# A change to a kernel

A Trainium2 kernel in Tile. Each change is traced through the code before it is run; then its result is given, and at the end why.

## The inputs

From the reference program:

~~~python
D_MODEL = 1024
BATCH = 1
SEQ = 2048
DEPTH = 1
DEC_BATCH = 1
DEC_SEQ = 32
PAST_LEN = 256
CHUNK = 64
N_PREV_CHUNKS = 8
BAND_CHUNKS = N_PREV_CHUNKS + 1
MIX_WIDTH = D_MODEL
A_WIDTH = MIX_WIDTH // 2
A_HEAD_DIM = 64
A_HEADS = A_WIDTH // A_HEAD_DIM
MAX_REL = 128
N_REL = 2 * MAX_REL + 1
B_WIDTH = MIX_WIDTH - A_WIDTH
B_HEAD_DIM = 64
B_HEADS = B_WIDTH // (2 * B_HEAD_DIM)
B_V_DIM = 2 * B_HEAD_DIM
ROPE_THETA = 500000.0
ROPE_DIM = B_HEAD_DIM // 4
EPS = 1e-6
Q_BLOCK = 128
IN_COLS = 4 * A_WIDTH + 4 * B_WIDTH
IN_SPLITS = tuple(int(v) for v in np.cumsum([A_WIDTH] * 4 + [B_WIDTH] * 4)[:-1])
kernel_name = "hybrid_chunkband_diffattn_stream_step"
_drawn_inputs = setup_inputs
def setup_inputs(seed: int = 0) -> dict:
    key = jax.random.key(seed)
    ks = jax.random.split(key, 17)
    a_keep = min(N_PREV_CHUNKS * CHUNK, PAST_LEN)
    nrm = lambda k, shape, sc: jax.random.normal(k, shape, jnp.float32) * sc
    return {
        'x_prompt': nrm(ks[0], (BATCH, SEQ, D_MODEL), 1.0),
        'x_sample': nrm(ks[1], (DEC_BATCH, DEC_SEQ, D_MODEL), 1.0),
        'cache_a_k': nrm(ks[2], (DEPTH, DEC_BATCH, a_keep, A_HEADS, A_HEAD_DIM), 1.0),
        'cache_a_v': nrm(ks[3], (DEPTH, DEC_BATCH, a_keep, A_HEADS, A_HEAD_DIM), 1.0),
        'cache_b_k': nrm(ks[4], (DEPTH, DEC_BATCH, PAST_LEN, B_HEADS, 2, B_HEAD_DIM), 1.0),
        'cache_b_v': nrm(ks[5], (DEPTH, DEC_BATCH, PAST_LEN, B_HEADS, B_V_DIM), 1.0),
        'norm_gain': 1.0 + nrm(ks[6], (DEPTH, D_MODEL), 0.05),
        'w_in': nrm(ks[7], (DEPTH, D_MODEL, IN_COLS), D_MODEL ** -0.5),
        'w_out': nrm(ks[8], (DEPTH, MIX_WIDTH, D_MODEL), MIX_WIDTH ** -0.5),
        'rel_bias': nrm(ks[9], (DEPTH, A_HEADS, N_REL), 0.1),
        'lambda_q1': nrm(ks[10], (DEPTH, B_HEAD_DIM), 0.1),
        'lambda_k1': nrm(ks[11], (DEPTH, B_HEAD_DIM), 0.1),
        'lambda_q2': nrm(ks[12], (DEPTH, B_HEAD_DIM), 0.1),
        'lambda_k2': nrm(ks[13], (DEPTH, B_HEAD_DIM), 0.1),
        'subln_gain': 1.0 + nrm(ks[14], (DEPTH, B_V_DIM), 0.05),
        'final_gain': 1.0 + nrm(ks[15], (D_MODEL,), 0.05),
    }
def setup_inputs(seed=0):
    import zlib
    import numpy as np
    out = dict(_drawn_inputs(seed))
    spreads = {}
    factors = {'rel_bias': 21.615, 'lambda_q1': 8.0, 'subln_gain': 3.574, 'lambda_q2': 3.622}
    for name, (base, spread) in spreads.items():
        noise = np.random.default_rng([zlib.crc32(name.encode()), seed]).standard_normal(out[name].shape)
        drawn = base * np.exp(spread * noise) if base else spread * noise
        out[name] = __import__('jax').numpy.asarray(drawn.astype(out[name].dtype))
    for name, factor in factors.items():
        out[name] = (out[name] * factor).astype(out[name].dtype)
    return out
~~~

## The kernel

This version passes the check below.

~~~python
from contextlib import ExitStack, contextmanager
import concourse.bass as bass
import concourse.tile as tile
from concourse import mybir
from concourse.masks import make_identity
from concourse._compat import with_exitstack
F32 = mybir.dt.float32
F32R = mybir.dt.float32r
AF = mybir.ActivationFunctionType
ALU = mybir.AluOpType
AX = mybir.AxisListType
P = 128
D = 1024
SEQ = 2048
NS = 32
PAST = 256
KT = D // P
NT = SEQ // P
NCH = NT // 2
EPS = 1e-6
LAMBDA_INIT = 0.2
NEG = -1.0e30
BAND = 640
SK = PAST + NS
@with_exitstack
def hybrid_step(
    ctx: ExitStack,
    tc: tile.TileContext,
    x_p: bass.AP,
    x_t: bass.AP,
    x_s: bass.AP,
    cak: bass.AP,
    cav: bass.AP,
    cbk: bass.AP,
    cbv: bass.AP,
    norm_gain: bass.AP,
    w_in: bass.AP,
    w_out: bass.AP,
    bias_p: bass.AP,
    bias_s: bass.AP,
    lams: bass.AP,
    subln: bass.AP,
    final_gain: bass.AP,
    rope_c: bass.AP,
    rope_s: bass.AP,
    y_p: bass.AP,
    y_s: bass.AP,
    akp: bass.AP,
    avp: bass.AP,
    bkp: bass.AP,
    bvp: bass.AP,
    aks: bass.AP,
    avs: bass.AP,
    bks: bass.AP,
    bvs: bass.AP,
):
    nc = tc.nc
    PE, DVE, ACT, POOL, SP = nc.tensor, nc.vector, nc.scalar, nc.gpsimd, nc.sync
    x_pv = x_p.rearrange("b s d -> (b s) d")
    x_sv = x_s.rearrange("b s d -> (b s) d")
    y_pv = y_p.rearrange("b s d -> (b s) d")
    y_sv = y_s.rearrange("b s d -> (b s) d")
    cakv = cak.rearrange("l b s h e -> (l b s) (h e)")
    cavv = cav.rearrange("l b s h e -> (l b s) (h e)")
    cbkv = cbk.rearrange("l b s h m e -> (l b s) (h m e)")
    cbvv = cbv.rearrange("l b s h e -> (l b s) (h e)")
    akpv = akp.rearrange("l b s h e -> (l b s) (h e)")
    avpv = avp.rearrange("l b s h e -> (l b s) (h e)")
    bkpv = bkp.rearrange("l b s h m e -> (l b s) (h m e)")
    bvpv = bvp.rearrange("l b s h e -> (l b s) (h e)")
    aksv = aks.rearrange("l b s h e -> (l b s) (h e)")
    avsv = avs.rearrange("l b s h e -> (l b s) (h e)")
    bksv = bks.rearrange("l b s h m e -> (l b s) (h m e)")
    bvsv = bvs.rearrange("l b s h e -> (l b s) (h e)")
    const = ctx.enter_context(tc.tile_pool(name="const", bufs=1))
    pool = ctx.enter_context(tc.tile_pool(name="work", bufs=2))
    psum = ctx.enter_context(tc.tile_pool(name="ps", bufs=1, space=bass.MemoryType.PSUM))
    dram = ctx.enter_context(tc.tile_pool(name="scratch", bufs=1, space=bass.MemoryType.DRAM))
    @contextmanager
    def ahead(n):
        tc.cur_priority -= n
        yield
        tc.cur_priority += n
    def e_tile(name):
        return pool.tile([P, 512], F32, name=name, tag="e", bufs=16)
    def row_tiles(name):
        return [e_tile(name + "0"), e_tile(name + "1")]
    def st_tile(name, n, bufs=4):
        return pool.tile([P, n], F32, name=name, tag=name, bufs=bufs)
    def s_psum():
        return psum.tile([P, 512], F32, name="s_ps", tag="s", bufs=3)
    def t_psum():
        return psum.tile([P, 512], F32, name="t_ps", tag="t", bufs=2)
    def o_psum():
        return psum.tile([P, 512], F32, name="o_ps", tag="o", bufs=1)
    def z_psum():
        return psum.tile([P, 512], F32, name="z_ps", tag="z", bufs=2)
    ACT.preload_act_table_set("natural_log_exp_and_others")
    ident = const.tile([P, P], F32, name="ident")
    make_identity(nc, ident)
    onesd = const.tile([P, P], F32, name="onesd")
    DVE.memset(onesd, 1.0 / P)
    eps_t = const.tile([P, 1], F32, name="eps_t")
    DVE.memset(eps_t, EPS)
    one_t = const.tile([P, 1], F32, name="one_t")
    DVE.memset(one_t, 1.0)
    ropec = const.tile([P, NT + 1, 16], F32, name="ropec")
    ropes = const.tile([P, NT + 1, 16], F32, name="ropes")
    gcol = const.tile([P, 1], F32, name="gcol")
    nlam = const.tile([P, 1], F32, name="nlam")
    hTs = const.tile([P, KT, 2 * NS], F32R, name="hTs")
    oTs = const.tile([P, KT, 2 * NS], F32R, name="oTs")
    qh = [const.tile([P, 2, 256], F32R, name=f"qh{i}") for i in range(2)]
    ql = [const.tile([P, 2, 256], F32R, name=f"ql{i}") for i in range(2)]
    for t in ql:
        POOL.memset(t[64:128, 0, :].bitcast(F32), 0.0)
        POOL.memset(t[0:64, 1, :].bitcast(F32), 0.0)
    rsd = const.tile([P, NT], F32, name="rsd")
    lamc = const.tile([2 * NS, 1], F32, name="lamc")
    DVE.memset(lamc, 1.0)
    qzs = const.tile([P, 2, NS], F32, name="qzs")
    POOL.memset(qzs, 0.0)
    hT_d = [dram.tile([P, 2, KT, 256], F32R, name=f"hTd{t}", tag=f"hTd{t}") for t in range(NCH)]
    rs_d = [dram.tile([1, 256], F32, name=f"rsd{t}", tag=f"rsd{t}") for t in range(NCH)]
    oT_d = [dram.tile([P, 2, KT, 256], F32R, name=f"oTd{t}", tag=f"oTd{t}") for t in range(NCH)]
    def dma_here(**kw):
        tc.keep_in_program_order(SP.dma_start(**kw))
    def small_loads():
        dma_here(out=ropec, in_=rope_c)
        dma_here(out=ropes, in_=rope_s)
        dma_here(out=gcol, in_=subln)
        DVE.tensor_scalar(gcol, gcol, 1.0 - LAMBDA_INIT, 0.0, ALU.mult, ALU.add)
        lt = e_tile("lt")
        lv = lt[:, 0:256].rearrange("p (a e) -> p a e", a=4)
        dma_here(out=lt[:, 0:256], in_=lams.broadcast_to([P, 256]))
        lp = lt[:, 256:384].rearrange("p (a e) -> p a e", a=2)
        DVE.tensor_tensor(lp, lv[:, 0:4:2, :], lv[:, 1:4:2, :], ALU.mult)
        ls = st_tile("ls", 2, 1)
        DVE.tensor_reduce(ls, lp, AX.X, ALU.add)
        le = st_tile("le", 2, 1)
        ACT.activation(le, ls, AF.Exp)
        DVE.scalar_tensor_tensor(nlam, le[:, 1:2], LAMBDA_INIT, le[:, 0:1], ALU.subtract, ALU.subtract)
        ACT.copy(out=lamc[NS:2 * NS], in_=nlam[NS:2 * NS])
    def raw_w(wsrc, k, ea):
        raw = pool.tile([P, BAND], F32, name="wraw", tag="ea", bufs=4)[:, 0:512] if ea else e_tile("wraw")
        SP.dma_start(out=raw, in_=wsrc[k])
        return raw
    def load_w(wsrc, cur_b, gain=None, tags=(("w", 10),) * KT, raws=None):
        his, los = [], []
        for k in range(KT):
            raw = raw_w(wsrc, k, cur_b) if raws is None else raws[k]
            tag, bufs = tags[k]
            w = pool.tile([P, 2, 512], F32R, name="w", tag=tag, bufs=bufs)
            hi, lo = w[:, 0, :], w[:, 1, :]
            g = 1.0 if gain is None else gain[:, k:k + 1]
            if raws is not None:
                ACT.activation(hi, raw, AF.Copy, scale=g)
                DVE.scalar_tensor_tensor(lo, raw, g, hi.bitcast(F32), ALU.mult, ALU.subtract)
            elif cur_b and gain is not None and k % 2 == 0:
                ACT.activation(hi, raw, AF.Copy, scale=g)
                POOL.tensor_scalar(raw, raw, g, 0.0, ALU.mult, ALU.add)
                POOL.tensor_tensor(lo, raw, hi.bitcast(F32), ALU.subtract)
            else:
                POOL.tensor_scalar(hi, raw, g, 0.0, ALU.mult, ALU.add)
                DVE.scalar_tensor_tensor(lo, raw, g, hi.bitcast(F32), ALU.mult, ALU.subtract)
            his.append(hi)
            los.append(lo)
        return his, los
    def rstd_of(ss, n, rows=P, out=None):
        v = st_tile("rv", 1)
        DVE.tensor_scalar(v[0:rows], ss[0:rows], 1.0 / n, EPS, ALU.mult, ALU.add)
        ln = st_tile("rln", 1, 2)
        ACT.activation(ln[0:rows], v[0:rows], AF.Ln)
        r = st_tile("rr", 1, 2)
        ACT.activation(r[0:rows], ln[0:rows], AF.Exp, scale=-0.5)
        q = st_tile("rq", 1, 2)
        DVE.scalar_tensor_tensor(q[0:rows], r[0:rows], r[0:rows, 0:1], v[0:rows], ALU.mult, ALU.mult)
        DVE.tensor_scalar(q[0:rows], q[0:rows], -0.5, 1.5, ALU.mult, ALU.add)
        r2 = st_tile("rr2", 1) if out is None else out
        DVE.tensor_tensor(r2[0:rows], r[0:rows], q[0:rows], ALU.mult)
        return r2
    def load_x(src, rows):
        xt = row_tiles("xt")
        for j in range(2):
            SP.dma_start(out=xt[j][0:rows], in_=src[:, j * 512:(j + 1) * 512])
        return xt
    def norm_rows(xt, rows):
        junk = e_tile("junk")
        ss = st_tile("ss", 2)
        for j in range(2):
            ACT.activation(junk[0:rows], xt[j][0:rows], AF.Square, accum_out=ss[0:rows, j:j + 1])
        s1 = st_tile("ss1", 1)
        DVE.tensor_tensor(s1[0:rows], ss[0:rows, 0:1], ss[0:rows, 1:2], ALU.add)
        r = rstd_of(s1, D, rows)
        for j in range(2):
            x = xt[j][0:rows]
            POOL.tensor_scalar(x, x, r[0:rows, 0:1], 0.0, ALU.mult, ALU.add)
        return xt
    def ht_tile():
        return pool.tile([P, 2, KT, 256], F32R, name="hT", tag="hT", bufs=2)
    def load_xT(c, js=range(4)):
        xs = [e_tile("xT").rearrange("p (k t) -> p k t", k=2) for _ in js]
        for x, j in zip(xs, js):
            SP.dma_start(out=x, in_=x_t[c, :, 2 * j:2 * j + 2, :])
        return xs
    def load_rows(c):
        return [load_x(x_pv[t * P:(t + 1) * P, :], P) for t in (2 * c, 2 * c + 1)]
    def rb_tile():
        return pool.tile([P, 256], F32, name="rb", tag="rb", bufs=2)
    def row_scales(c, rows):
        for tt in range(2):
            t = 2 * c + tt
            ss = st_tile("ss", 2)
            for j in range(2):
                x = rows[tt][j]
                ACT.activation(x, x, AF.Square, accum_out=ss[:, j:j + 1])
            s1 = st_tile("ss1", 1)
            DVE.tensor_tensor(s1, ss[:, 0:1], ss[:, 1:2], ALU.add)
            rstd_of(s1, D, P, rsd[:, t:t + 1])
        tp = t_psum()
        for tt in range(2):
            t = 2 * c + tt
            PE.transpose(out=tp[:, tt * P:(tt + 1) * P], in_=rsd[:, t:t + 1].broadcast_to([P, P]), identity=ident)
        rb = rb_tile()
        DVE.tensor_copy(out=rb, in_=tp[:, 0:256])
        SP.dma_start(out=rs_d[c], in_=rb[0:1])
        return rb
    def load_scales(c):
        rb = rb_tile()
        SP.dma_start(out=rb, in_=rs_d[c].broadcast_to([P, 256]))
        return rb
    def make_hT(c, loaded):
        xs, rows = loaded
        with ahead(250):
            hT = ht_tile()
            for j, xv in enumerate(xs):
                ks = slice(2 * j, 2 * j + 2)
                ACT.copy(out=hT[:, 0, ks, :], in_=xv)
                POOL.tensor_tensor(hT[:, 1, ks, :], xv, hT[:, 0, ks, :].bitcast(F32), ALU.subtract)
            rb = row_scales(c, rows)
            SP.dma_start(out=hT_d[c].bitcast(F32), in_=hT.bitcast(F32))
        return hT, rb
    def make_hTs():
        h = norm_rows(load_x(x_sv, NS), NS)
        tp = t_psum()
        for k in range(KT):
            j = k % 4
            PE.transpose(out=tp[:, k * NS:(k + 1) * NS], in_=h[k // 4][0:NS, j * P:(j + 1) * P], identity=ident[0:NS, 0:NS])
        tv = tp[:, 0:KT * NS].rearrange("p (k t) -> p k t", k=KT)
        ACT.copy(out=hTs[:, :, 0:NS], in_=tv)
        DVE.tensor_tensor(hTs[:, :, NS:2 * NS], tv, hTs[:, :, 0:NS].bitcast(F32), ALU.subtract)
    def load_T(src):
        hT = ht_tile()
        SP.dma_start(out=hT[:, 0].bitcast(F32), in_=src[:, 0].bitcast(F32))
        SP.dma_start(out=hT[:, 1].bitcast(F32), in_=src[:, 1].bitcast(F32))
        return hT
    def project(hT, tt, W, zp, cols):
        his, los = W
        ts = slice(tt * P, (tt + 1) * P)
        for k in range(KT):
            PE.matmul(zp, hT[:, 0, k, ts], his[k][:, cols], start=(k == 0), stop=False)
            PE.matmul(zp, hT[:, 0, k, ts], los[k][:, cols], start=False, stop=False)
            PE.matmul(zp, hT[:, 1, k, ts], his[k][:, cols], start=False, stop=(k == KT - 1))
    def project_T(hT, W, zp, cols):
        his, los = W
        for k in range(KT):
            PE.matmul(zp, his[k][:, cols], hT[:, 0, k, :], start=(k == 0), stop=False)
            PE.matmul(zp, his[k][:, cols], hT[:, 1, k, :], start=False, stop=False)
            PE.matmul(zp, los[k][:, cols], hT[:, 0, k, :], start=False, stop=(k == KT - 1))
    def project_s(T, W, zp):
        his, los = W
        for k in range(KT):
            PE.matmul(zp[0:2 * NS], T[:, k, :], his[k], start=(k == 0), stop=False)
            PE.matmul(zp[0:2 * NS], T[:, k, :], los[k], start=False, stop=(k == KT - 1))
    def rope(zv, ct, st, rows, n):
        ta = pool.tile([P, 2, 4, 16], F32, name="ropet", tag="ropet", bufs=1)
        tb = pool.tile([P, 2, 4, 16], F32, name="ropeu", tag="ropeu", bufs=1)
        tav, tbv = ta[0:rows, 0:n], tb[0:rows, 0:n]
        sh = [rows, n, 4, 16]
        DVE.tensor_tensor(tav, zv[:, :, :, 0:16], ct.unsqueeze(2).broadcast_to(sh), ALU.mult)
        sh = [rows, n, 4, 8]
        DVE.tensor_tensor(tbv[:, :, :, 0:8], zv[:, :, :, 8:16], st[:, :, 0:8].unsqueeze(2).broadcast_to(sh), ALU.mult)
        DVE.tensor_tensor(tbv[:, :, :, 8:16], zv[:, :, :, 0:8], st[:, :, 8:16].unsqueeze(2).broadcast_to(sh), ALU.mult)
        DVE.tensor_tensor(zv[:, :, :, 0:16], tav, tbv, ALU.add)
    def silu(g, rows, n, by=None):
        gt_full = pool.tile([P, 256], F32, name="gate", tag="gate", bufs=3)
        ga_full = pool.tile([P, 256], F32, name="gabs", tag="gabs", bufs=2)
        gt, ga = gt_full[0:rows, 0:n], ga_full[0:rows, 0:n]
        if by is None:
            DVE.tensor_copy(out=gt, in_=g)
        else:
            DVE.tensor_tensor(gt, g, by, ALU.mult)
        ACT.activation(ga, gt, AF.Abs)
        ACT.activation(ga, ga, AF.Exp, scale=-1.0)
        ACT.activation(ga, ga, AF.Ln, bias=one_t[0:rows])
        DVE.scalar_tensor_tensor(ga, gt, 0.0, ga, ALU.min, ALU.subtract)
        ACT.activation(ga, ga, AF.Exp)
        POOL.tensor_tensor(gt, gt, ga, ALU.mult)
        return gt_full
    parity = [0]
    def chunk_qkv(u, isB, c, hR, W, kss, vts):
        hT, rb = hR
        z = pool.tile([P, 2, 384], F32, name="z", tag="z", bufs=2)
        z0 = 0 if isB else 128
        for tt in range(2):
            zp = z_psum()
            project(hT, tt, W, zp[:, z0:384], slice(z0, 384))
            ACT.activation(z[:, tt, z0:384], zp[:, z0:384], AF.Copy, scale=rsd[:, 2 * c + tt:2 * c + tt + 1])
        if not isB:
            qp = z_psum()
            project_T(hT, W, qp[:, 0:256], slice(0, 128))
            DVE.tensor_tensor(qp[:, 0:256], qp[:, 0:256], rb, ALU.mult)
        i = u % 4
        if isB:
            zr = z[:, :, 0:256].rearrange("p t (g e) -> p t g e", g=4)
            rope(zr, ropec[:, 2 * c:2 * c + 2, :], ropes[:, 2 * c:2 * c + 2, :], P, 2)
        for tt in range(2):
            t = 2 * c + tt
            if isB:
                SP.dma_start(out=bkpv[t * P:(t + 1) * P, i * P:(i + 1) * P], in_=z[:, tt, 128:256])
                SP.dma_start(out=bvpv[t * P:(t + 1) * P, i * P:(i + 1) * P], in_=z[:, tt, 256:384])
            elif t >= 12:
                r0 = (t - 12) * P
                SP.dma_start(out=akpv[r0:r0 + P, i * P:(i + 1) * P], in_=z[:, tt, 128:256])
                SP.dma_start(out=avpv[r0:r0 + P, i * P:(i + 1) * P], in_=z[:, tt, 256:384])
        with ahead(150):
            tp = t_psum()
            for tt in range(2):
                PE.transpose(out=tp[:, tt * P:(tt + 1) * P], in_=z[:, tt, 128:256], identity=ident)
                if isB:
                    PE.transpose(out=tp[:, 256 + tt * P:256 + (tt + 1) * P], in_=z[:, tt, 0:128], identity=ident)
            if c % 2 == 0:
                kss.append(pool.tile([P, 2, 512], F32R, name="ks", tag="ks", bufs=5))
            ks = kss[c // 2][:, :, (c % 2) * 256:(c % 2 + 1) * 256]
            tk = tp[:, 0:256]
            tq = tp[:, 256:512] if isB else qp[:, 0:256]
            par = parity[0]
            parity[0] ^= 1
            QH, QL = qh[par], ql[par]
            lo_, hi_ = slice(0, 64), slice(64, 128)
            ACT.copy(out=ks[lo_, 0, :], in_=tk[lo_])
            ACT.copy(out=ks[hi_, 1, :], in_=tk[hi_])
            DVE.tensor_tensor(ks[hi_, 0, :], tk[lo_], ks[lo_, 0, :].bitcast(F32), ALU.subtract)
            DVE.tensor_tensor(ks[lo_, 1, :], tk[hi_], ks[hi_, 1, :].bitcast(F32), ALU.subtract)
            ACT.activation(QH[lo_, 0, :], tq[lo_], AF.Copy, scale=0.125)
            ACT.activation(QH[hi_, 0, :], tq[lo_], AF.Copy, scale=0.125)
            ACT.activation(QH[lo_, 1, :], tq[hi_], AF.Copy, scale=0.125)
            ACT.activation(QH[hi_, 1, :], tq[hi_], AF.Copy, scale=0.125)
            DVE.scalar_tensor_tensor(QL[lo_, 0, :], tq[lo_], 0.125, QH[lo_, 0, :].bitcast(F32), ALU.mult, ALU.subtract)
            DVE.scalar_tensor_tensor(QL[hi_, 1, :], tq[hi_], 0.125, QH[hi_, 1, :].bitcast(F32), ALU.mult, ALU.subtract)
        yield QH, QL
        with ahead(-30):
            gp = z_psum()
            project_T(hT, W, gp[:, 0:256], slice(384, 512))
        if c % 2 == 0:
            vtt = pool.tile([P, 4, 2, P], F32R, name="vt", tag="vt", bufs=5)
            vts.append(vtt[:, 0:2])
            vts.append(vtt[:, 2:4])
        vt = vts[c]
        zv = z[:, :, 256:384]
        if isB:
            vh, vl = vt[:, :, 0, :], vt[:, :, 1, :]
            POOL.tensor_scalar(vh, zv, 1.0, 0.0, ALU.mult, ALU.add)
            POOL.tensor_tensor(vl, zv, vh.bitcast(F32), ALU.subtract)
        else:
            for m in range(2):
                src = zv[:, :, 64 * m:64 * m + 64]
                vh = vt[:, :, m, 64 * m:64 * m + 64]
                vl = vt[:, :, m, 64 - 64 * m:128 - 64 * m]
                POOL.tensor_scalar(vh, src, 1.0, 0.0, ALU.mult, ALU.add)
                DVE.tensor_tensor(vl, src, vh.bitcast(F32), ALU.subtract)
        gate = silu(gp[:, 0:256], P, 256, rb)
        yield gate
    def qk(sp, QH, QL, ks, m, tt, k0, k1):
        if k1 - k0 == 1:
            if k0 % 2:
                k0 -= 1
            else:
                k1 += 1
        qs = slice(tt * P, (tt + 1) * P)
        w = (k1 - k0) * P
        kc = slice(k0 * P, k1 * P)
        PE.matmul(sp[:, 0:w], QH[:, m, qs], ks[:, m, kc], start=True, stop=False)
        PE.matmul(sp[:, 0:w], QL[:, m, qs], ks[:, m, kc], start=False, stop=True)
        return k0
    def split_p(blocks, kind):
        ph = pool.tile([P, 4, P], F32R, name="ph", tag="ph", bufs=2)
        pl = pool.tile([P, 4, P], F32R, name="pl", tag="pl", bufs=2)
        tp = t_psum()
        for i, b in enumerate(blocks):
            PE.transpose(out=tp[:, i * P:(i + 1) * P], in_=b, identity=ident)
        n = len(blocks)
        tv = tp[:, 0:n * P].rearrange("p (b t) -> p b t", b=n)
        hv, lv = ph[:, 0:n, :], pl[:, 0:n, :]
        ACT.copy(out=hv, in_=tv)
        DVE.tensor_tensor(lv, tv, hv.bitcast(F32), ALU.subtract)
        cut = {"full": 2, "diag": 2, "first": 1}[kind]
        return [(t[:, 0:cut, :], t[:, cut:n, :]) for t in (ph, pl)]
    def emit_pv(ops, first, last, prio):
        wide = [k for k, o in enumerate(ops) if o[0].shape[1] == 256]
        a, z = wide[0], wide[-1]
        seq = [a] + [k for k in range(len(ops)) if k != a and k != z] + [z]
        for n, k in enumerate(seq):
            o, v, p = ops[k]
            with ahead(prio):
                PE.matmul(o, v, p, start=(first and n == 0), stop=(last and n == len(seq) - 1))
    def cols_of(kind, kk):
        return slice(128, 256) if (kind, kk) == ("diag", 1) else slice(0, 128) if (kind, kk) == ("first", 0) else slice(0, 256)
    def finish_o(u, c, gate, o_src, isB):
        og = pool.tile([P, 256], F32, name="og", tag="og", bufs=2)
        POOL.tensor_tensor(og, o_src, gate, ALU.mult)
        oT = pool.tile([P, 2, 256], F32R, name="oT", tag="oT", bufs=1)
        ACT.copy(out=oT[:, 0, :], in_=og)
        POOL.tensor_tensor(oT[:, 1, :], og, oT[:, 0, :].bitcast(F32), ALU.subtract)
        SP.dma_start(out=oT_d[c][:, :, u, :].bitcast(F32), in_=oT.bitcast(F32))
    def subnorm(ob, n, src=None):
        sq = pool.tile([P, 256], F32, name="sq", tag="sq", bufs=1)
        op, vp = ob[:, 0:n] if src is None else src, ob[:, 256:256 + n]
        ACT.activation(sq[:, 0:n], op, AF.Square)
        PE.matmul(vp, onesd, sq[:, 0:n], start=True, stop=True)
        rs = pool.tile([P, 256], F32, name="rs", tag="rs", bufs=1)
        ACT.activation(rs[:, 0:n], vp, AF.Ln, bias=eps_t)
        ACT.activation(rs[:, 0:n], rs[:, 0:n], AF.Exp, scale=-0.5)
        on = pool.tile([P, 256], F32, name="on", tag="on", bufs=1)
        DVE.scalar_tensor_tensor(on[:, 0:n], op, gcol[:, 0:1], rs[:, 0:n], ALU.mult, ALU.mult)
        return on
    def softmax_diff(nb, nmx, sm, rows=P):
        a = st_tile("da", 8, 3)
        av = a.rearrange("p (m b) -> p m b", m=2)[0:rows, :, 0:nb]
        r = st_tile("dr", 2)
        if nb == 1:
            DVE.reciprocal(av, sm)
            DVE.tensor_scalar(av[:, 1], av[:, 1], nlam[0:rows, 0:1], 0.0, ALU.mult, ALU.add)
            return av
        nm = st_tile("dn", 2)
        DVE.tensor_reduce(nm[0:rows], nmx, AX.X, ALU.min)
        f = st_tile("df", 8)
        fv = f.rearrange("p (m b) -> p m b", m=2)[0:rows, :, 0:nb]
        DVE.tensor_tensor(fv, nm[0:rows].unsqueeze(2).broadcast_to([rows, 2, nb]), nmx, ALU.subtract)
        ACT.activation(fv, fv, AF.Exp)
        fs = st_tile("dfs", 8)
        fsv = fs.rearrange("p (m b) -> p m b", m=2)[0:rows, :, 0:nb]
        DVE.tensor_tensor(fsv, fv, sm, ALU.mult)
        DVE.tensor_reduce(r[0:rows], fsv, AX.X, ALU.add)
        DVE.reciprocal(r[0:rows], r[0:rows])
        DVE.tensor_scalar(r[0:rows, 1:2], r[0:rows, 1:2], nlam[0:rows, 0:1], 0.0, ALU.mult, ALU.add)
        DVE.tensor_tensor(av, fv, r[0:rows].unsqueeze(2).broadcast_to([rows, 2, nb]), ALU.mult)
        return av
    def attn_b(u, c, kss, vts, QH, QL):
        kss = list(kss)
        attn = []
        vts = list(vts)
        for tt in range(2):
            t = 2 * c + tt
            nk = (t + 1) * P
            nb = (nk + 511) // 512
            nmx = st_tile("nmx", 8, 3).rearrange("p (m b) -> p m b", m=2)
            sm = st_tile("sm", 8, 3).rearrange("p (m b) -> p m b", m=2)
            es = []
            for b in range(nb):
                w = min(512, nk - b * 512)
                eb = []
                for m in range(2):
                    sp = s_psum()
                    qk(sp, QH, QL, kss[b], m, tt, 0, w // P)
                    if b == nb - 1:
                        DVE.memset(sp[0:64, w - 64:w], NEG)
                    DVE.tensor_reduce(nmx[:, m, b:b + 1], sp[:, 0:w], AX.X, ALU.max, negate=True)
                    e = e_tile("e")
                    ACT.activation(e[:, 0:w], sp[:, 0:w], AF.Exp, bias=nmx[:, m, b:b + 1], accum_out=sm[:, m, b:b + 1])
                    eb.append(e)
                es.append((eb, w))
            av = softmax_diff(nb, nmx[:, :, 0:nb], sm[:, :, 0:nb])
            row = []
            for b, (eb, w) in enumerate(es):
                POOL.tensor_scalar(eb[0][:, 0:w], eb[0][:, 0:w], av[:, 0, b:b + 1], 0.0, ALU.mult, ALU.add)
                if b in (1, 3):
                    ACT.activation(eb[1][:, 0:w], eb[1][:, 0:w], AF.Copy, scale=av[:, 1, b:b + 1])
                    POOL.tensor_tensor(eb[1][:, 0:w], eb[1][:, 0:w], eb[0][:, 0:w], ALU.add)
                else:
                    DVE.scalar_tensor_tensor(eb[1][:, 0:w], eb[1][:, 0:w], av[:, 1, b:b + 1], eb[0][:, 0:w], ALU.mult, ALU.add)
                row.append(eb[1])
            attn.append(row)
        gate, vtc = yield
        vts = vts[:c] + [vtc]
        def blk(tt, kt):
            return attn[tt][kt // 4][:, (kt % 4) * P:(kt % 4 + 1) * P]
        op = o_psum()
        for kp in range(c + 1):
            k0, k1 = 2 * kp, 2 * kp + 1
            kind = "full" if kp < c else "diag"
            if kp < c:
                pts = split_p([blk(0, k0), blk(1, k0), blk(0, k1), blk(1, k1)], kind)
            else:
                pts = split_p([blk(0, k0), blk(1, k0), blk(1, k1)], kind)
            new = []
            for kk in range(2):
                o = op[:, cols_of(kind, kk)]
                vh, vl = vts[kp][:, kk, 0, :], vts[kp][:, kk, 1, :]
                new += [(o, vh, pts[0][kk]), (o, vl, pts[0][kk]), (o, vh, pts[1][kk])]
            emit_pv(new, kp == 0, kp == c, -250)
        on = subnorm(op, 256)
        finish_o(u, c, gate, on, True)
    def attn_a(u, c, kss, vts, QH, QL, bias):
        c0 = max(0, c - 2)
        kss, vts = list(kss), list(vts)
        rows = {}
        for m in range(2):
            for tt in range(2):
                t = 2 * c + tt
                k0 = max(0, t - 4)
                w = (t - k0 + 1) * P
                with ahead(-250):
                    nmx = st_tile("nma", 1, 6)
                    e = pool.tile([P, BAND], F32, name="ea", tag="ea", bufs=4)
                    ev = e[:, 0:w]
                    mx = None
                    for j in range(k0 // 4, t // 4 + 1):
                        ka, kb = max(k0, 4 * j), min(t + 1, 4 * j + 4)
                        sp = s_psum()
                        kf = qk(sp, QH, QL, kss[j], m, tt, ka - 4 * j, kb - 4 * j)
                        wd, es, bs, ss = (kb - ka) * P, (ka - k0) * P, (ka - t + 4) * P, (ka - 4 * j - kf) * P
                        m2 = st_tile("mxa", 1, 8)
                        DVE.tensor_tensor_reduce(e[:, es:es + wd], sp[:, ss:ss + wd], bias[:, m, bs:bs + wd], 1.0,
                                                 NEG if mx is None else mx, ALU.add, ALU.max, m2)
                        mx = m2
                    DVE.tensor_scalar(nmx, mx, -1.0, 0.0, ALU.mult, ALU.add)
                    sm = st_tile("sma", 1, 6)
                    ACT.activation(ev, ev, AF.Exp, bias=nmx, accum_out=sm)
                    DVE.reciprocal(sm, sm)
                    POOL.tensor_scalar(ev, ev, sm[:, 0:1], 0.0, ALU.mult, ALU.add)
                rows[m, tt] = (e, k0)
        gate, vtc = yield
        vts = vts[:c] + [vtc]
        op = o_psum()
        for m in range(2):
            def blk(tt, kt):
                e, k0 = rows[m, tt]
                return e[:, (kt - k0) * P:(kt - k0 + 1) * P]
            oc = slice(m * 256, (m + 1) * 256)
            for cc in range(c0, c + 1):
                k0, k1 = 2 * cc, 2 * cc + 1
                kind = "diag" if cc == c else "first" if cc == c - 2 else "full"
                if cc == c:
                    pts = split_p([blk(0, k0), blk(1, k0), blk(1, k1)], "diag")
                elif cc == c - 2:
                    pts = split_p([blk(0, k0), blk(0, k1), blk(1, k1)], "first")
                else:
                    pts = split_p([blk(0, k0), blk(1, k0), blk(0, k1), blk(1, k1)], "full")
                new = []
                for kk in range(2):
                    cs = cols_of(kind, kk)
                    o = op[:, m * 256 + cs.start:m * 256 + cs.stop]
                    v = vts[cc][:, kk, m, :]
                    new += [(o, v, pts[0][kk]), (o, v, pts[1][kk])]
                emit_pv(new, cc == c0, cc == c, -30)
        ot = pool.tile([P, 256], F32, name="on", tag="on", bufs=1)
        lo_, hi_ = slice(0, 64), slice(64, 128)
        ACT.copy(out=ot[lo_], in_=op[hi_, 0:256])
        ACT.copy(out=ot[hi_], in_=op[lo_, 256:512])
        DVE.tensor_tensor(ot[lo_], op[lo_, 0:256], ot[lo_], ALU.add)
        DVE.tensor_tensor(ot[hi_], op[hi_, 256:512], ot[hi_], ALU.add)
        finish_o(u, c, gate, ot, False)
    def sample_unit(u, isB, W):
        i = u % 4
        cols = slice(i * P, (i + 1) * P)
        ck, cv = (cbkv, cbvv) if isB else (cakv, cavv)
        zp = z_psum()
        project_s(hTs, W, zp)
        zs = pool.tile([P, 512], F32, name="zs", tag="zs", bufs=1)
        ACT.copy(out=zs[0:NS], in_=zp[NS:2 * NS])
        DVE.tensor_tensor(zs[0:NS], zp[0:NS], zs[0:NS], ALU.add)
        if isB:
            rope(zs[0:NS, 0:256].rearrange("p (t g e) -> p t g e", t=1, g=4), ropec[0:NS, NT:NT + 1, :], ropes[0:NS, NT:NT + 1, :], NS, 1)
            SP.dma_start(out=bksv[:, cols], in_=zs[0:NS, 128:256])
            SP.dma_start(out=bvsv[:, cols], in_=zs[0:NS, 256:384])
        else:
            SP.dma_start(out=aksv[PAST - NS:PAST, cols], in_=zs[0:NS, 128:256])
            SP.dma_start(out=avsv[PAST - NS:PAST, cols], in_=zs[0:NS, 256:384])
        gate = silu(zs[0:NS, 384:512], NS, P)
        yield
        kv = e_tile("kvs").rearrange("p (a t e) -> p a t e", a=2, t=2)
        SP.dma_start(out=kv[:, 0], in_=ck[:, cols].rearrange("(t p) e -> p t e", p=P))
        SP.dma_start(out=kv[:, 1], in_=cv[:, cols].rearrange("(t p) e -> p t e", p=P))
        R = 2 * NS
        if not isB:
            bsm = e_tile("bsm")
            for m in range(2):
                SP.dma_start(out=bsm[m * NS:(m + 1) * NS, 0:SK], in_=bias_s[:, 2 * i + m, :])
        tp = t_psum()
        for j in range(2):
            PE.transpose(out=tp[:, j * P:(j + 1) * P], in_=kv[:, 0, j, :], identity=ident)
        PE.transpose(out=tp[:, 256:288], in_=zs[0:NS, 128:256], identity=ident[0:NS, 0:NS])
        PE.transpose(out=tp[:, 288:320], in_=zs[0:NS, 0:128], identity=ident[0:NS, 0:NS])
        PE.transpose(out=tp[:, 320:352], in_=gate[0:NS, 0:P], identity=ident[0:NS, 0:NS])
        kT = e_tile("kTs")
        ACT.copy(out=kT[:, 0:SK], in_=tp[:, 0:SK])
        ACT.copy(out=kT[:, SK:SK + NS], in_=tp[:, 320:352])
        ACT.activation(qzs[0:64, 0, :], tp[0:64, 288:320], AF.Copy, scale=0.125)
        ACT.activation(qzs[64:128, 1, :], tp[64:128, 288:320], AF.Copy, scale=0.125)
        sp = s_psum()
        PE.matmul(sp[0:R, 0:SK], qzs.rearrange("p m t -> p (m t)"), kT[:, 0:SK], start=True, stop=True)
        e = e_tile("es")
        ev = e[0:R, 0:SK]
        src = sp[0:R, 0:SK]
        if not isB:
            DVE.tensor_tensor(ev, src, bsm[0:R, 0:SK], ALU.add)
            src = ev
        nm = st_tile("rv", 1)
        sm = st_tile("ss1", 1)
        DVE.tensor_reduce(nm[0:R], src, AX.X, ALU.max, negate=True)
        ACT.activation(ev, src, AF.Exp, bias=nm[0:R], accum_out=sm[0:R])
        DVE.reciprocal(sm[0:R], sm[0:R])
        if isB:
            DVE.tensor_tensor(sm[0:R], sm[0:R], lamc, ALU.mult)
        POOL.tensor_scalar(ev, ev, sm[0:R, 0:1], 0.0, ALU.mult, ALU.add)
        op = o_psum()
        tp2 = t_psum()
        for j in range(3):
            w = min(P, SK - j * P)
            PE.transpose(out=tp2[0:w, j * R:(j + 1) * R], in_=e[0:R, j * P:j * P + w], identity=ident[0:R, 0:R])
        pT = e_tile("pTs")
        ACT.copy(out=pT[:, 0:2 * R], in_=tp2[:, 0:2 * R])
        ACT.copy(out=pT[0:NS, 2 * R:3 * R], in_=tp2[0:NS, 2 * R:3 * R])
        for j in range(3):
            rhs = pT[:, j * R:(j + 1) * R]
            if j < 2:
                PE.matmul(op[:, 0:R], kv[:, 1, j, :], rhs, start=(j == 0), stop=False)
            else:
                PE.matmul(op[:, 0:R], zs[0:NS, 256:384], rhs[0:NS], start=False, stop=True)
        og = pool.tile([P, 256], F32, name="og", tag="og", bufs=2)
        gT = kT[:, SK:SK + NS]
        if isB:
            ACT.copy(out=og[:, NS:R], in_=op[:, NS:R])
            DVE.tensor_tensor(og[:, 0:NS], op[:, 0:NS], og[:, NS:R], ALU.add)
            on = subnorm(op, NS, og[:, 0:NS])
            DVE.tensor_tensor(og[:, 0:NS], on[:, 0:NS], gT, ALU.mult)
        else:
            DVE.tensor_tensor(og[0:64, 0:NS], op[0:64, 0:NS], gT[0:64], ALU.mult)
            DVE.tensor_tensor(og[64:128, 0:NS], op[64:128, NS:2 * NS], gT[64:128], ALU.mult)
        ACT.copy(out=oTs[:, u, 0:NS], in_=og[:, 0:NS])
        DVE.tensor_tensor(oTs[:, u, NS:2 * NS], og[:, 0:NS], oTs[:, u, 0:NS].bitcast(F32), ALU.subtract)
    ngain = const.tile([P, KT], F32, name="ngain")
    with ahead(1100):
        SP.dma_start(out=ngain, in_=norm_gain)
    order = [0, 4, 5, 1, 6, 2, 7, 3]
    pend = None
    pend_s = None
    def finish(gen, late):
        try:
            gen.send(late)
        except StopIteration:
            pass
    steps = [(n, c) for n in range(len(order)) for c in range(NCH)]
    wsrc = w_in[order[0] // 4, order[0] % 4]
    xs0, raws = [], []
    with ahead(1000):
        for j in range(4):
            xs0 += load_xT(0, (j,))
            raws += [raw_w(wsrc, k, k < 4) for k in (2 * j, 2 * j + 1)]
    def get_hT(i):
        if i >= len(steps):
            return None
        n, c = steps[i]
        if n == 0:
            hT = make_hT(c, xts.pop(c))
            return hT
        return load_T(hT_d[c]), load_scales(c)
    xts = {0: (xs0, load_rows(0))}
    with ahead(250):
        Ws = {0: load_w(wsrc, True, ngain, raws=raws)}
    hTn = get_hT(0)
    xts[1] = load_xT(1), load_rows(1)
    for i, (n, c) in enumerate(steps):
        u = order[n]
        isB = u >= 4
        W = Ws[n]
        if c == 0:
            kss, vts = [], []
        nu = order[n + 1] if n + 1 < len(order) else 4
        if (c == 3 and nu < 4) or i == 0:
            lu = u if i == 0 else nu
            bias = pool.tile([P, 2, BAND], F32, name="bias", tag="bias", bufs=1)
            dma_here(out=bias, in_=bias_p[:, 2 * lu:2 * lu + 2, :])
            POOL.memset(bias[0:64, :, BAND - 64:BAND], NEG)
            POOL.memset(bias[64:128, :, 0:64], NEG)
        qkv = chunk_qkv(u, isB, c, hTn, W, kss, vts)
        QH, QL = next(qkv)
        gate = None
        if n == 0 and c + 2 < NCH:
            xts[c + 2] = load_xT(c + 2), load_rows(c + 2)
        hTn = get_hT(i + 1)
        if n == 0 and c == 1:
            small_loads()
        if n == 1 and c == 1:
            dma_here(out=aksv[0:PAST - NS, :], in_=cakv[NS:PAST, :])
            dma_here(out=avsv[0:PAST - NS, :], in_=cavv[NS:PAST, :])
        if n == 0 and c == NCH - 3:
            make_hTs()
        if c == NCH - 1 and n + 1 < len(order):
            v = order[n + 1]
            Ws[n + 1] = load_w(w_in[v // 4, v % 4], isB, ngain)
        prev = pend
        pend = attn_b(u, c, kss, vts, QH, QL) if isB else attn_a(u, c, kss, vts, QH, QL, bias)
        next(pend)
        late = (next(qkv), vts[c])
        if prev:
            finish(prev, plate)
        plate = late
        mid = n > 0 and not isB
        if c == 0 or (mid and c == 4):
            for _ in pend_s or ():
                pass
        if c == (2 if mid else NCH - 2):
            pend_s = sample_unit(u, isB, W)
            next(pend_s)
    W0 = load_w(w_out[0], order[-1] >= 4)
    W1 = load_w(w_out[1], order[-1] >= 4, None, (("ks", 5),) * 4 + (("vt", 5),) * 4)
    finish(pend, late)
    fg = row_tiles("fg")
    for j in range(2):
        SP.dma_start(out=fg[j], in_=final_gain[:, j * 512:(j + 1) * 512].broadcast_to([P, 512]))
    oT = None
    for t in range(NT + 1):
        rows = P if t < NT else NS
        yt = row_tiles("y")
        if t < NT and t % 2 == 0:
            oT = load_T(oT_d[t // 2])
        ss = st_tile("ss", 2)
        for half, W in enumerate((W0, W1)):
            cs = slice(half * 512, (half + 1) * 512)
            y = yt[half][0:rows]
            SP.dma_start(out=y, in_=x_pv[t * P:(t + 1) * P, cs] if t < NT else x_sv[:, cs])
            zp = z_psum()
            if t < NT:
                project(oT, t % 2, W, zp, slice(0, 512))
            else:
                project_s(oTs, W, zp)
                ys = e_tile("ys")
                ACT.copy(out=ys[0:NS], in_=zp[NS:2 * NS])
                DVE.tensor_tensor(y, y, ys[0:NS], ALU.add)
            DVE.tensor_tensor(y, zp[0:rows], y, ALU.add)
            sq = e_tile("sqf")
            ACT.activation(sq[0:rows], y, AF.Square, accum_out=ss[0:rows, half:half + 1])
        s1 = st_tile("ss1", 1)
        DVE.tensor_tensor(s1[0:rows], ss[0:rows, 0:1], ss[0:rows, 1:2], ALU.add)
        r = rstd_of(s1, D, rows)
        dst = y_pv[t * P:(t + 1) * P, :] if t < NT else y_sv
        for half in range(2):
            cs = slice(half * 512, (half + 1) * 512)
            y = yt[half][0:rows]
            DVE.scalar_tensor_tensor(y, y, r[0:rows, 0:1], fg[half][0:rows], ALU.mult, ALU.mult)
            SP.dma_start(out=dst[:, cs], in_=y)
_INS = ['x_prompt', 'x_t', 'x_sample', 'cache_a_k', 'cache_a_v', 'cache_b_k', 'cache_b_v', 'norm_gain', 'w_in', 'w_out',
        'bias_p', 'bias_s', 'lams', 'subln', 'final_gain', 'rope_c', 'rope_s']
_OUTS = [((1, 2048, 1024), 'float32'), ((1, 32, 1024), 'float32'),
         ((1, 1, 512, 8, 64), 'float32'), ((1, 1, 512, 8, 64), 'float32'),
         ((1, 1, 2048, 4, 2, 64), 'float32'), ((1, 1, 2048, 4, 128), 'float32'),
         ((1, 1, 256, 8, 64), 'float32'), ((1, 1, 256, 8, 64), 'float32'),
         ((1, 1, 32, 4, 2, 64), 'float32'), ((1, 1, 32, 4, 128), 'float32')]
def _layout(inputs):
    import numpy as np
    a = {k: np.asarray(v) for k, v in inputs.items()}
    w = a['w_in'][0].reshape(KT, P, 2, 4, 4, P)
    r = {k: a[k] for k in ('x_prompt', 'x_sample', 'cache_a_k', 'cache_a_v', 'cache_b_k', 'cache_b_v', 'norm_gain')}
    r['x_t'] = a['x_prompt'][0].reshape(NCH, 256, KT, P).transpose(0, 3, 2, 1)
    r['w_in'] = w.transpose(2, 4, 0, 1, 3, 5).reshape(2, 4, KT, P, 512)
    r['w_out'] = a['w_out'][0].reshape(KT, P, 2, 512).transpose(2, 0, 1, 3)
    rb = a['rel_bias'][0]
    idx = np.clip(np.arange(P)[:, None] + 512 - np.arange(BAND)[None, :], -128, 128) + 128
    r['bias_p'] = rb[:, idx].transpose(1, 0, 2)
    idx = np.clip(PAST + np.arange(NS)[:, None] - np.arange(SK)[None, :], -128, 128) + 128
    r['bias_s'] = rb[:, idx].transpose(1, 0, 2)
    r['lams'] = np.concatenate([a['lambda_q1'], a['lambda_k1'], a['lambda_q2'], a['lambda_k2']], axis=1)
    r['subln'] = a['subln_gain'].reshape(P, 1)
    r['norm_gain'] = a['norm_gain'].reshape(KT, P).T
    r['final_gain'] = a['final_gain'].reshape(1, D)
    inv = (500000.0 ** (-np.arange(0, 16, 2) / 16)).astype(np.float32)
    pos = np.zeros((NT + 1, P), np.float32)
    pos[:NT] = np.arange(SEQ).reshape(NT, P)
    pos[NT, :NS] = PAST + np.arange(NS)
    ang = (pos[:, :, None] * inv).astype(np.float64)
    c, s = np.cos(ang).astype(np.float32), np.sin(ang).astype(np.float32)
    r['rope_c'] = np.concatenate([c, c], axis=2).transpose(1, 0, 2)
    r['rope_s'] = np.concatenate([-s, s], axis=2).transpose(1, 0, 2)
    return r
def kernel(**inputs):
    import numpy as _np
    import concourse.bacc as _bacc
    import concourse.tile as _tile
    from concourse import mybir as _mybir
    from concourse.bass_utils import run_bass_kernel_spmd as _run
    laid = _layout(inputs)
    nc = _bacc.Bacc("TRN2", target_bir_lowering=False, num_devices=1)
    arrays, args = {}, []
    for name in _INS:
        a = _np.ascontiguousarray(laid[name])
        arrays[f"in_{name}_dram"] = a
        args.append(nc.dram_tensor(f"in_{name}_dram", a.shape, _mybir.dt.from_np(a.dtype), kind="ExternalInput").ap())
    for i, (shape, dtype) in enumerate(_OUTS):
        dt = _mybir.dt.from_np(_np.dtype(dtype))
        args.append(nc.dram_tensor(f"out_{i}_dram", shape, dt, kind="ExternalOutput").ap())
    with _tile.TileContext(nc, schedule_with_timeline_sim=True) as tc:
        hybrid_step(tc, *args)
    r = _run(nc, [arrays], core_ids=[0])
    return tuple(r.results[0][f"out_{i}_dram"] for i in range(len(_OUTS)))
~~~

## The check

Each version is built for the chip and then run in the instruction-level simulator with its race detector on. The run must end, and the outputs must be finite and agree with the reference within bounds. A version can fail by a data race, a semaphore race, a deadlock, NaN or inf, wrong values, a read of memory that it has not written, or a refusal by the build. The simulator fills memory that was never written with NaN and refuses most reads of bytes that still belong to an earlier tile. Tile gives a tile its slot at its first write; tiles of one tag take their slots in the order in which the code first writes them, while other ready work may be reordered; a deadlock over slots is found when the kernel is built. The race detector takes semaphore waits and drains, with what follows from them, as order. Queue order serves between TensorE's matmuls and transposes, except in the row-tile case below; on another engine it does not order a compute instruction's write after an earlier compute instruction's read, whatever the distance. It also counts as data races, when nothing orders them, two engines on one PSUM bank and 32-partition quadrant, reads included; two matmuls from different row tiles of one tiling mode into one bank and quadrant; and two Pool instructions in which different Q7 cores both read or both write the same 16 partitions, the cores being counted from each operand's start partition. A wait on an engine's compute instruction covers its earlier compute instructions. Most reads of SBUF or PSUM bytes last written under another tensor's name are refused, padding included.

## Change 1, to the kernel above

~~~diff
--- before.py
+++ after.py
@@ -643,7 +643,7 @@
     ngain = const.tile([P, KT], F32, name="ngain")
     with ahead(1100):
         SP.dma_start(out=ngain, in_=norm_gain)
-    order = [0, 4, 5, 1, 6, 2, 7, 3]
+    order = [0, 4, 1, 5, 2, 6, 3, 7]
     pend = None
     pend_s = None
     def finish(gen, late):
@@ -722,6 +722,9 @@
         SP.dma_start(out=fg[j], in_=final_gain[:, j * 512:(j + 1) * 512].broadcast_to([P, 512]))
     oT = None
     for t in range(NT + 1):
+        if t == 1:
+            for _ in pend_s:
+                pass
         rows = P if t < NT else NS
         yt = row_tiles("y")
         if t < NT and t % 2 == 0:
~~~

### Trace

1. Hunk 1 changes `order` to `[0, 4, 1, 5, 2, 6, 3, 7]`. It moves the weight loads, the `bias` loads (tag "bias", bufs=1), the `cur_b` choice of raw tag ("e" or "ea"), the W1 loads into tags "ks"/"vt", and the `sample_unit` timing. Hunk 2 resumes `pend_s` at t == 1 of the output loop. That emits a sample unit's second half: tags "e", "s", "t", "o", "og", "sq", "rs", "on", and a write of `oTs[:, u]`.

2. Sample units: is each one finished once? Creation follows `c == (2 if mid else NCH - 2)`, and draining follows `c == 0 or (mid and c == 4)`.
   - n=0 (u0, mid False): created at c=6, drained at n=1 c=0.
   - n=1 (u4): created at c=6, drained at n=2 c=0.
   - n=2 (u1, mid): created at c=2, drained at c=4; n=3 c=0 iterates an exhausted generator.
   - n=7 (u7, B): created at c=6, with no later c=0.
   
   Only hunk 2 finishes u7. It writes `oTs[:, 7, ...]` at t=1, and `project_s(oTs, W, zp)` reads it at t=16. All eight columns are written before the read.

3. What does the resumed u7 read? Its `W` was used before the yield, so the rebinding of `W` in the output loop has no effect: it is a local of the generator. Its `zs` is the last holder of its bufs=1 tag. Its `gate` has three slots: c=6's gate, the sample's and c=7's. No further gate is asked for, so no later tile waits for the sample's slot.

4. Bias: `(c == 3 and nu < 4) or i == 0` fires at i=0, n=1, n=3 and n=5, for u=1, 2, 3. Each firing is inside a B unit. The preceding A unit's reads of `bias` lie in the first half of `attn_a`, already emitted by `next(pend)`, so the single slot can be released. At n=7 `nu` defaults to 4, but the last unit is now B and needs no bias.

5. Raw weights: `load_w(w_in[v // 4, v % 4], isB, ngain)` takes "ea" when the current unit is B. For 4→1, eight raws pass through four slots before unit 1's score tiles, each raw consumed by its own split. For A→B the raws use "e". At the end `order[-1] >= 4` is now True, so W0 and W1 use "ea", which no later attention tile needs. With gain None, `cur_b and gain is not None` is false and the POOL/DVE branch runs on `[:, 0:512]`, all of it filled by the DMA.

6. W1 slots: is there a cycle? "ks" has five slots, and unit 7's four tiles are last read by `qk` in `next(pend)`, all before W1. "vt" is tighter: `finish(pend, late)` for B at c=7 loops kp=0..7 and reads all four vt tiles, after the W1 code. One slot is free, so W1's k=5, 6, 7 wait for those reads. The finish needs "t", "ph", "pl", "o", "sq", "rs", "on", "og" and "oT", and no "ks", "vt", "ea" or new "e" tile. It does not depend on W1, so other ready work can go first. No cycle arises.

7. Tag "e": unit 7 at c=7 has nb=4 for both tt, so 16 tiles; eight release after the combine and eight at the finish. Then fg (2), y (2) and two sqf follow, while the t=0 second-half projection waits for W1 and hence for the finish. The finish asks for no "e". At t=1 come kvs, kTs, es and pTs: with fg and the y tiles the held count stays below 16. Nothing earlier waits on them.

8. PSUM: u7's second half uses "s", "t", "o"; the projections use "z". Live tiles own separate banks, so `start=True` in the sample's `op` cannot clear a projection's bits; the Trainium skill's PSUM page says the clear covers one 2 KiB bank. `subnorm` starts columns 256 upward after the `op` group has stopped, so no open sum is lost.

9. Statistics: the sample takes "rv" and "ss1" (bufs=4) between t=0 and t=1, and both are short-lived. `qzs` keeps its zero halves, because only the two diagonal halves are rewritten. Shapes and pool sizes are unchanged, so the space total does not grow.

10. The riskiest new access is W1's writing of "vt" slots still read by `finish(pend, late)`; step 6 closes it, since the finish asks for nothing W1 holds. The late sample is closed by the t == 1 drain preceding the t == NT read. The forecast is a pass, with a small remainder for slot scheduling at the tail.

Verdict before the run: it passes the check (chance of passing: 88 in 100).

### Result

The version passed the check.

## Why change 1 passed

A near version read memory that it had not written, or went out of bounds:

~~~text
RuntimeError: Attempt to read data for sbuf tensor oTs_83 (id: 15) accessed memory that's uninitialized
~~~

From that version to this one:

~~~diff
--- before.py
+++ after.py
@@ -723,4 +723,7 @@
     oT = None
     for t in range(NT + 1):
+        if t == 1:
+            for _ in pend_s:
+                pass
         rows = P if t < NT else NS
         yt = row_tiles("y")
~~~

The new `order` ends on 7, a B unit. For such a unit `mid` is False, so `sample_unit` is created at `c == NCH - 2`, that is at c=6. The drain `if c == 0 or (mid and c == 4)` has no later step to run in, because n=7 is the last. The generator stays at its bare `yield`, and the two lines that write `oTs[:, u, 0:NS]` and `oTs[:, u, NS:2 * NS]` for u=7 are not emitted.

The near version lacked only the `if t == 1:` loop over `pend_s`. At t=16 `project_s(oTs, W, zp)` runs k from 0 to 7 and reads `T[:, 7, :]`. The message names `oTs_83` as uninitialized, which fits that read; the column is likely, since the message gives no index.

With the drain at t == 1 the second half is emitted before the sample row, so all eight columns are written first. In the original kernel the last unit was 3, an A unit with `mid` True: its sample was created at c=2 and drained at c=4.

The rule comes from the check as stated: a version fails by a read of memory that it has not written. No wait had to be added by hand, since Tile orders the write and the read.

On a chip. No chip run of this version is shown, and a pass in the simulator leaves that open.

The trace in hindsight. The forecast was right. Step 2 decided it: it found that u7 has no later c=0 and that only the added loop finishes it before t=16. One sentence of step 4 is false: it says that each firing of the bias load is inside a B unit, but the firing at i=0 is in unit 0, an A unit, and loads that unit's own bias (`lu = u if i == 0 else nu`). That firing is the first use of the slot, so the step's conclusion stands. Step 10 names the "vt" reuse as the riskiest access, while the near run shows the missing drain to be the demonstrated break; steps 1, 2 and 10 do cover that drain. The pass settles, for this build and simulator run, the slot doubts of steps 6 and 7: W1's tiles in "ks" and "vt" and the late sample's "e" tiles produced no deadlock.

To carry over. When the order of units driving deferred generators changes, check which unit is last and whether each suspended generator is still resumed before its output is read.
